# A change to a kernel

A Trainium2 kernel in raw Bass. Each change is traced through the code before it is run; then its result is given, and at the end why.

## The inputs

From the reference program:

~~~python
D_MODEL = 1024
BATCH = 1
SEQ = 1024
DEPTH = 1
DEC_BATCH = 8
DEC_SEQ = 8
PAST_LEN = 1024
PAGE_SIZE = 128
N_META = 16
EPS = 1e-6
ROPE_THETA = 10000.0
MLA_HEADS = 8
Q_LORA = 256
KV_LORA = 128
NOPE_DIM = 64
ROPE_DIM = 32
V_DIM = 64
MLA_SCALE = 1.0 / math.sqrt(NOPE_DIM + ROPE_DIM)
Q_BLOCK = 128
RET_HEADS = 8
RET_DK = 64
RET_DV = 64
RET_CHUNK = 128
MIX_WIDTH = MLA_HEADS * V_DIM + RET_HEADS * RET_DV
IN_WIDTH = Q_LORA + KV_LORA + ROPE_DIM + 3 * RET_HEADS * RET_DK + RET_HEADS * RET_DV
PEER_HEADS = 8
N_KEYS = 128
N_EXPERTS = N_KEYS * N_KEYS
PEER_KEY_DIM = 128
PEER_TOPK = 16
PEER_BLOCK = 128
kernel_name = 'hymba_mla_retention_peer_step'
_drawn_inputs = setup_inputs
def setup_inputs(seed: int = 0) -> dict:
    key = jax.random.key(seed)
    ks = jax.random.split(key, 24)
    n_pages = PAST_LEN // PAGE_SIZE
    n_used = DEC_BATCH * n_pages
    n_pool = (n_used * 5) // 4
    nrm = lambda k, shp, sc: jax.random.normal(k, shp, jnp.float32) * sc
    gain = lambda k, n: 1.0 + 0.02 * jax.random.normal(k, (DEPTH, n), jnp.float32)
    page_table = jax.random.permutation(ks[5], n_pool)[:n_used].astype(jnp.int32).reshape(DEC_BATCH, n_pages)
    return {
        'x_prompt': nrm(ks[0], (BATCH, SEQ, D_MODEL), 1.0),
        'x_sample': nrm(ks[1], (DEC_BATCH, DEC_SEQ, D_MODEL), 1.0),
        'cache_ckv': nrm(ks[2], (DEPTH, n_pool, PAGE_SIZE, KV_LORA), 1.0),
        'cache_krope': nrm(ks[3], (DEPTH, n_pool, PAGE_SIZE, ROPE_DIM), 1.0),
        'state_ret': nrm(ks[4], (DEPTH, DEC_BATCH, RET_HEADS, RET_DK, RET_DV), 0.1),
        'page_table': page_table,
        'meta_tokens': nrm(ks[6], (N_META, D_MODEL), 1.0),
        'g_mix': gain(ks[7], D_MODEL),
        'w_in': nrm(ks[8], (DEPTH, D_MODEL, IN_WIDTH), D_MODEL ** -0.5),
        'g_q': gain(ks[9], Q_LORA),
        'w_uq': nrm(ks[10], (DEPTH, Q_LORA, MLA_HEADS, NOPE_DIM + ROPE_DIM), Q_LORA ** -0.5),
        'g_kv': gain(ks[11], KV_LORA),
        'w_uk': nrm(ks[12], (DEPTH, KV_LORA, MLA_HEADS, NOPE_DIM), KV_LORA ** -0.5),
        'w_uv': nrm(ks[13], (DEPTH, KV_LORA, MLA_HEADS, V_DIM), KV_LORA ** -0.5),
        'w_out': nrm(ks[14], (DEPTH, MIX_WIDTH, D_MODEL), MIX_WIDTH ** -0.5),
        'g_ffn': gain(ks[15], D_MODEL),
        'w_query': nrm(ks[16], (DEPTH, D_MODEL, PEER_HEADS * PEER_KEY_DIM), D_MODEL ** -0.5),
        'sub_keys': nrm(ks[17], (DEPTH, PEER_HEADS, 2, N_KEYS, PEER_KEY_DIM // 2), (PEER_KEY_DIM // 2) ** -0.5),
        'u_experts': nrm(ks[18], (DEPTH, N_EXPERTS, D_MODEL), D_MODEL ** -0.5),
        'v_experts': nrm(ks[19], (DEPTH, N_EXPERTS, D_MODEL), 0.5),
        'g_final': 1.0 + 0.02 * jax.random.normal(ks[20], (D_MODEL,), jnp.float32),
    }
def setup_inputs(seed=0):
    import zlib
    import numpy as np
    out = dict(_drawn_inputs(seed))
    spreads = {}
    factors = {'g_q': 5.784, 'g_final': 2.935}
    for name, (base, spread) in spreads.items():
        noise = np.random.default_rng([zlib.crc32(name.encode()), seed]).standard_normal(out[name].shape)
        drawn = base * np.exp(spread * noise) if base else spread * noise
        out[name] = __import__('jax').numpy.asarray(drawn.astype(out[name].dtype))
    for name, factor in factors.items():
        out[name] = (out[name] * factor).astype(out[name].dtype)
    return out
~~~

## The kernel

This version passes the check below. Parts that the changes do not touch are left out, as marked.

~~~python
from contextlib import ExitStack
import numpy as np
import concourse.bass as bass
from concourse import mybir
F32 = mybir.dt.float32
BF16 = mybir.dt.bfloat16
U32 = mybir.dt.uint32
U16 = mybir.dt.uint16
I32 = mybir.dt.int32
ACT = mybir.ActivationFunctionType
ALU = mybir.AluOpType
AX = mybir.AxisListType.X
P = 128
D = 1024
NCH = D // P
# ... lines 16 to 29 left out
TOPK = 16
# ... lines 31 to 33 left out
RN = 8
AUX = 2 * RN
NR = AUX + 7
# ... lines 37 to 45 left out
ITEMS = [
    [(0, 1), (1, 1), (1, 0)] + [(c, t) for c in range(2, NWC) for t in (1, 0) if t or c in KEPT] +
    [(0, 0), (0, 2), (1, 2), (2, 0), (2, 2)] + [(c, t) for c in range(3, NWC) for t in (0, 2) if t or c not in KEPT]]
ITEMS += [[(c, t) for c in range(NWC) for t in q] for q in PASSES[1:]]
PARKED = {}
for _n, _q in enumerate(ITEMS):
    for _c, _t in _q:
        if _t != 1 and not (_t == 0 and _c in KEPT):
            PARKED[_c, _t] = len(PARKED)
# ... lines 55 to 61 stand in the diff
def last_slot(t):
    return P * t - 1 if t <= NTILE else NSLOT - 1
def stage(st, t):
    n = len(ITEMS[t]) + 1 if st == "items" else PARTS[st]
    return [(st, t, k) for k in range(n)]
def mixed(a, b):
    out, j = [], 0
    for i, x in enumerate(a):
        out.append(x)
        while j * len(a) < (i + 1) * len(b):
            out.append(b[j])
            j += 1
    return out + b[j:]
def pieces(t):
    return 4 if t == 1 else 2
def plan():
    turns = [[] for _ in range(NSLOT + LAG + 4)]
    def spread(items, lo, hi):
        for i, x in enumerate(items):
# ... lines 81 to 95 stand in the diff
    spread(stage("items", 1), 26, 160)
    spread(prep(2), 190, 208)
    spread(stage("items", 2), 208, 4 * P + 28)
    for t in range(1, NTILE):
# ... lines 100 to 106 stand in the diff
        if t + 2 <= NTILE:
            spread(stage("lda", t + 2), at + 64, at + 65)
            spread(stage("kv", t + 2) + stage("q", t + 2), at + 96, at + 128)
    at = P * (NTILE - 2)
    spread(stage("lds", SMP), at + 62, at + 100)
    spread(stage("kv", SMP) + stage("q", SMP), at + 92, at + 104)
    spread(stage("atts", SMP) + stage("rets", SMP), at + 104, at + 182)
    at += P
    spread(top(NTILE, 1), at, at + 40)
    spread(tail(SMP), at + 54, at + 78)
    spread(top(SMP, 0) + top(SMP, 1), at + 78, at + 118)
    return first, turns
# ... lines 119 to 121 left out
    def to(self, k):
        while self.now < k:
            yield
def build(nc, A, marks):
    new_marks, totals = {}, {}
    ctx = ExitStack()
    with ctx:
        def sb(name, shape, dt=F32):
            return ctx.enter_context(nc.sbuf_tensor(name, shape, dt))
# ... lines 131 to 133 left out
        keysT = sb("keysT", [P, H, P])
# ... lines 135 to 151 left out
        T1 = sb("T1", [P, D])
        B1 = sb("B1", [P, D])
        PP = sb("PP", [P, 1152])
        scr = sb("scr", [P, 1152])
# ... lines 156 to 162 left out
        SC = sb("SC", [P, 2 * D])
# ... lines 164 to 185 left out
        R = sb("R", [P, NR, D])
        PS = ctx.enter_context(nc.psum_tensor("PS", [P, 8 * 512], F32))
        prd = nc.dram_tensor("prd", (SMP * P, IN_W), F32).ap()
        def bank(b, lo=0, hi=512):
            return PS[:, 512 * b + lo:512 * b + hi]
        Y = PS[:, 0:1024]
        two = lambda b: PS[:, 512 * b:512 * b + 1024]
# ... lines 193 to 198 left out
        gq = gcol[:, NCH:NCH + 2]
# ... lines 200 to 202 left out
        sst = R[:, AUX:AUX + 2, :].rearrange("p a (b c e) -> p (a b) c e", b=4, c=4)
        cachev = [R[:, AUX + 2, :], R[:, AUX + 3, :]]
        kcT = R[:, AUX + 4, :]
        kdb = R[:, AUX + 4, :]
        krcT = R[0:ROPE, AUX + 5, :]
        krc = [R[:, AUX + 6, 0:256], R[:, AUX + 6, 256:512]]
        latS = R[:, AUX + 6, 512:1024]
        pgt = stg[0:1, 0, 0:DEC_B * PAGES].bitcast(I32)
        def gffn_half(n):
# ... lines 212 to 219 stand in the diff
        def ckv_of(t):
            return ckvS[:] if t else best[:].rearrange("p h k -> p (h k)")
        def kr_of(t):
# ... lines 223 to 228 left out
        X_IN = {1: xb[:, 1, :], 0: SC[:, 0:D], 2: xb[:, 0, :]}
        X_N = {1: xb[:, 0, :], 0: SC[:, 0:D], 2: SC[:, D:2 * D]}
        X_T = {1: hb[:, 0, :], 0: R[:, 21, :], 2: R[:, 20, :]}
        def p_in(n, j):
            return R[:, AUX + 3 + j, :] if n else X_IN[PASSES[0][j]]
        def p_xn(n, j):
            return R[:, AUX + 3 + j, :] if n else X_N[PASSES[0][j]]
        def p_xT(n, j):
            return R[:, AUX + j, :] if n else X_T[PASSES[0][j]]
        def p_cols(c):
            return WCH * c, min(WCH * c + WCH, IN_W)
        def p_chunk(n, c):
            i = AUX + 3 + 2 * (c % 2) if n else 2 * c
            lo, hi = p_cols(c)
            return R[:, i:i + 2, :].rearrange("p a d -> p (a d)")[:, 0:NCH * (hi - lo)].rearrange("p (c n) -> p c n", c=NCH)
        def w_rows(c):
            lo, hi = p_cols(c)
            return A["t_win"][:, NCH * lo:NCH * hi].rearrange("p (c n) -> p c n", c=NCH)
        def p_turn(n, j, f):
            return bank(4) if n or j == 2 else bank(2 * j + f)
        def p_bank(n, i):
            return bank(4) if n else bank(i % 2)
        def w_bufs(t):
# ... lines 252 to 257 stand in the diff
             "trg0", "trg1", "ld_id", "early", "const", "ld_w", "kv_out", "ckvr", "y0", "y1", "st_in", "st_out", "late",
             "pg", "cv0", "cv1"]
        S = {n: ctx.enter_context(nc.semaphore(n + "_done" if n in ("dve", "act", "pe", "pool") else n)) for n in names}
        dve_done, act_done, pe_done, pool_done = S["dve"], S["act"], S["pe"], S["pool"]
# ... lines 262 to 264 left out
            def count(self, name=None, s=None, by=1):
                s = s or self.own
                totals[s] = totals.get(s, 0) + by
                if name is not None:
                    assert (s, name) not in new_marks, (s, name)
                    new_marks[(s, name)] = totals[s]
                return by
            def at(self, s, name):
                assert not marks or (s, name) in marks, (s, name)
                return marks.get((s, name), 1)
# ... lines 275 to 277 left out
        def run(steps, peer):
            live = {}
            def go(items):
                for st, t, k in items:
                    if st not in steps:
                        continue
                    if k == 0:
                        p = Part()
                        live[st, t] = (p, steps[st](p, t))
                    p, gen = live[st, t]
                    p.now = k
                    next(gen, None)
                    if k == len(stage(st, t)) - 1:
                        p.now = 10 ** 6
                        for _ in gen:
                            raise AssertionError((st, t))
            go(FIRST)
            for g, items in enumerate(TURNS):
                go(items)
                if peer is not None:
                    peer(g)
        block = ctx.enter_context(nc.Block())
        @block.sync
        def _(e):
            c = Counter("sp")
            def dma(out, in_, s, name):
                e.dma_start(out, in_).then_inc(S[s], c.count(name, s, 16))
# ... lines 305 to 331 left out
            def prep(p, nj):
# ... lines 333 to 337 left out
                if n:
                    if j == 0:
                        e.wait_ge(pe_done, c.at("pe", f"P{n - 1}_{len(ITEMS[n - 1]) - 1}"))
                    t = PASSES[n][j]
                    dma(p_in(n, j), x_rows[P * (t - 1):P * t, :], f"px{j}", f"x{n}_{j}")
            def items(p, n):
# ... lines 344 to 365 left out
            def kv(p, t):
                yield from p.to(2)
                e.wait_ge(dve_done, c.at("dve", f"kv{t}"))
# ... lines 369 to 385 left out
            def lda(p, t):
                yield from p.to(0)
                e.wait_ge(dve_done, c.at("dve", f"ret{t - 1}"))
# ... lines 389 to 393 left out
            def parked(t, k):
                if t == SMP and k in KEPT:
                    e.wait_ge(S["pr0st"], c.at("pr0st", "pr0"))
                else:
                    e.wait_ge(S[f"ps{PARKED[k, t % SMP] % 2}"], c.at(f"ps{PARKED[k, t % SMP] % 2}", f"{t % SMP}_{k}"))
            def ldb(p, t):
# ... lines 400 to 404 left out
            def lds(p, t):
                yield from lda(p, t)
                yield from ldb(p, t)
                e.wait_ge(pe_done, c.at("pe", f"P2_{len(ITEMS[2]) - 1}"))
# ... lines 409 to 416 left out
                e.wait_ge(dve_done, c.at("dve", f"nb{NTILE}_{H - 1}"))
                dma(mask16[:], A["c_new"], "late", "all")
                for k in range(2):
                    at = len(PARKED) - 1 - k
                    e.wait_ge(S[f"ps{at % 2}"], c.at(f"ps{at % 2}", f"{INTO[at][1]}_{INTO[at][0]}"))
                dma(pgt, A["page_table"].rearrange("(o b) g -> o (b g)", o=1), "pg", "pages")
                for b in range(2):
                    for f in range(4):
                        yield from p.to(19 + 4 * b + f)
                        if b == 0 and f == 0:
                            e.wait_ge(S["pg"], c.at("pg", "pages"))
# ... lines 428 to 438 left out
            def atts(p, t):
# ... lines 440 to 443 left out
            def rets(p, t):
# ... lines 445 to 450 left out
            def load_w(t, m, p):
                nb = w_bufs(t)
                which = "o" if m < NCH else "q"
                if m >= nb:
                    j = m - nb
                    at = f"used {'o' if j < NCH else 'q'}{t}_{j % NCH}"
                    e.wait_ge(pe_done, c.at("pe", at))
                elif t == 1:
                    e.wait_ge(pe_done, c.at("pe", f"P0_{ITEMS[0].index((1, 2))}"))
                elif t == 2:
                    e.wait_ge(S["pr0st"], c.at("pr0st", "pr0"))
                    e.wait_ge(pe_done, c.at("pe", "meta su"))
                else:
                    e.wait_ge(pe_done, c.at("pe", f"used q{t - 1}_{NCH - 1}"))
                w = A["w_out" if which == "o" else "w_query"].rearrange("o k n -> (o k) n")
                k = m % NCH
                dma(w_buf(t, m), w[k * P:(k + 1) * P, :], f"w{m % nb}", f"{which}{t}_{k}")
            def out(p, t):
                nb = w_bufs(t)
# ... lines 470 to 478 stand in the diff
                    yield from p.to(1 + m - nb - NCH)
                    load_w(t, m, p)
            def peer(g):
# ... lines 482 to 496 left out
            def load_x(t):
                if t > 2:
                    e.wait_ge(S[f"y{t % 2}"], c.at(f"y{t % 2}", f"y{t - 2}"))
                if t == SMP:
                    dma(xb[0:NSMP, t % 2, :], A["x_sample"].rearrange("b t d -> (b t) d"), f"xb{t % 2}", f"a{t}")
# ... lines 502 to 508 stand in the diff
        def _(e):
            c = Counter("pool")
            e.memset(SC[:, 0:D], 0.0).then_inc(pool_done, c.count("x cleared"))
# ... lines 512 to 516 left out
            def gather(dst, table, index, s, name):
                e.indirect_dma_start(dst, None, table, bass.IndirectOffsetOnAxis(ap=index, axis=0)).then_inc(
                    S[s], c.count(name, s, 16))
            def index(s):
                t = tile_of(s)
                return idxS[:, s - P * NTILE:s - P * NTILE + 1] if t == SMP else idx[:, t % 2, s % P:s % P + 1]
            def peer(s):
# ... lines 524 to 533 stand in the diff
                    e.wait_ge(dve_done, c.at("dve", "idxS"))
                elif t < SMP and s % P % (P // pieces(t)) == 0:
                    e.wait_ge(dve_done, c.at("dve", f"top{t}_{s % P * pieces(t) // P}"))
                gather(pair(s), A["t_uv"], index(s), f"uv{s % RN}", f"u{s}")
            run({}, peer)
        @block.tensor
        def _(e):
            c = Counter("pe")
            mm = e.matmul
            def transposes(src, n, dst, rows=P):
                for k in range(n):
                    m = e.transpose(dst(k), src(k), ident[0:rows, 0:rows])
                return m
            def prep(p, nj):
                n, j = nj // 4, nj % 4
                for f in range(2):
                    yield from p.to(2 + 2 * f)
                    if f == 0:
                        e.wait_ge(dve_done, c.at("dve", f"xn{n}_{j}"))
                        if n == 0 and j == 0:
                            e.wait_ge(S["ld_id"], c.at("ld_id", "gq"))
                        if n and j == 0:
                            e.wait_ge(act_done, c.at("act", f"P{n - 1}_{len(ITEMS[n - 1]) - 1}"))
# ... lines 557 to 562 left out
            def items(p, n):
                for i, (k, t) in enumerate(ITEMS[n]):
# ... lines 565 to 568 left out
                    e.wait_ge(S[wc], c.at(wc, f"P{n}_{k}"))
# ... lines 570 to 575 left out
                    for q in range(NCH):
                        m = mm(p_bank(n, i)[:, 0:hi - lo], p_xT(n, j)[:, P * q:P * q + P], w[:, q, :],
                               start=q == 0, stop=q == NCH - 1)
                    m.then_inc(pe_done, c.count(f"P{n}_{i}"))
            def kv(p, t):
                yield from p.to(3)
                e.wait_ge(dve_done, c.at("dve", f"kv{t}"))
# ... lines 583 to 589 stand in the diff
                    e.wait_ge(act_done, c.at("act", f"cqn{t}"))
                    e.transpose(bank(5, 2 * P, 3 * P), B1[:, 0:P], ident[:])
                    m = e.transpose(bank(5, 3 * P, 4 * P), B1[:, P:2 * P], ident[:])
                m.then_inc(pe_done, c.count(f"kvT{t}"))
            def meta(p, t):
                yield from p.to(2)
                e.wait_ge(dve_done, c.at("dve", "meta kd"))
                e.wait_ge(act_done, c.at("act", "kvT0"))
                for q in range(4):
                    m = mm(bank(5, P * q, P * q + P), ckvT[:, 144 + P * q:272 + P * q],
                           source(0, C_RV + P * q, C_RV + P * q + P), start=True, stop=True)
                m.then_inc(pe_done, c.count("meta su"))
            def q(p, t):
                yield from p.to(0)
                e.wait_ge(act_done, c.at("act", f"kvT{t}"))
                if t == 1:
                    e.wait_ge(S["ld_w"], c.at("ld_w", "w"))
                for n in range(2):
                    for k in range(2):
                        m = mm(bank(2 + n, 0, 384), T1[:, P * k:P * k + P], w_uq[:, k, 384 * n:384 * n + 384],
# ... lines 610 to 626 left out
            def att(p, t):
# ... lines 628 to 640 left out
                for h in range(H):
                    yield from p.to(4 * h)
                    if h == 0:
                        e.wait_ge(act_done, c.at("act", f"qlat{t}"))
                        e.wait_ge(S["ckvr"], c.at("ckvr", f"{t}"))
                    else:
                        e.wait_ge(dve_done, c.at("dve", f"nb{t}_{h - 1}"))
# ... lines 648 to 651 left out
                    m.then_inc(pe_done, c.count(f"S{t}_{h}"))
# ... lines 653 to 687 left out
            def ret(p, t):
# ... lines 689 to 705 left out
            def atts(p, t):
# ... lines 707 to 713 left out
                for b in range(DEC_B):
# ... lines 715 to 717 left out
                    else:
                        e.wait_ge(act_done, c.at("act", f"qlat{t}"))
                        e.wait_ge(S["ckvr"], c.at("ckvr", f"{t}"))
                    e.wait_ge(S[f"cv{b % 2}"], c.at(f"cv{b % 2}", f"k{b}7"))
# ... lines 722 to 735 left out
                    mm(at, qr, krT[:, DEC_T * b:DEC_T * b + DEC_T], start=False, stop=True).then_inc(
# ... lines 737 to 750 left out
            def rets(p, t):
# ... lines 752 to 763 left out
                e.wait_ge(S["st_in"], c.at("st_in", f"s1{DEC_B - 1}"))
# ... lines 765 to 780 left out
            def out(p, t):
                yield from p.to(0)
                e.wait_ge(dve_done, c.at("dve", f"ret{t}"))
# ... lines 784 to 789 left out
                for k in range(NCH):
# ... lines 791 to 795 left out
                    e.wait_ge(S[f"w{m % w_bufs(t)}"], c.at(f"w{m % w_bufs(t)}", f"o{t}_{k}"))
# ... lines 797 to 799 left out
                    m.then_inc(pe_done, c.count(f"used o{t}_{k}"))
            def norm2(p, t):
                yield from p.to(0)
                e.wait_ge(dve_done, c.at("dve", f"res{t}"))
                if t == 1:
                    e.wait_ge(S["const"], c.at("const", "all"))
# ... lines 806 to 813 left out
            def query(p, t):
                for k in range(NCH):
# ... lines 816 to 818 left out
                    m = k + NCH
                    w = w_buf(t, m)
                    e.wait_ge(S[f"w{m % w_bufs(t)}"], c.at(f"w{m % w_bufs(t)}", f"q{t}_{k}"))
                    for n in range(2):
                        m = mm(bank(2 + n), T1[:, P * k:P * k + P], w[:, 512 * n:512 * n + 512],
                               start=k == 0, stop=k == NCH - 1)
                    m.then_inc(pe_done, c.count(f"used q{t}_{k}"))
                yield from p.to(9)
                e.wait_ge(act_done, c.at("act", f"qq{t}"))
                transposes(lambda k: scr[:, P * k:P * k + P], H,
                           lambda k: two(5)[:, P * k:P * k + P]).then_inc(pe_done, c.count(f"qqT{t}"))
                yield from p.to(11)
                e.wait_ge(act_done, c.at("act", f"qqT{t}"))
                for h in range(H):
                    for s in range(2):
# ... lines 834 to 839 stand in the diff
                    return
                t = tile_of(s)
                begins = s == P * (t - 1)
                if begins and t > 1:
                    e.wait_ge(dve_done, c.at("dve", f"ysum{t - 1}"))
                if s == 0:
                    e.wait_ge(act_done, c.at("act", f"P0_{len(ITEMS[0]) - 1}"))
                e.wait_ge(act_done, c.at("act", f"d{s}"))
                for n in range(2):
                    m = mm(bank(n), diag[:, s % DR, :], pair(s)[:, D + 512 * n:D + 512 * n + 512],
# ... lines 850 to 856 stand in the diff
            act = e.activation
            def settle():
                e.wait_ge(act_done, c.here())
            def root(dst, ss, scale, name, eps=0):
                settle()
                act(dst, ss, ACT.Sqrt, bias=epsc[:, eps:eps + 1], scale=scale).then_inc(act_done, c.count(name))
            def prep(p, nj):
                n, j = nj // 4, nj % 4
                yield from p.to(0)
                e.wait_ge(S[f"px{j}"], c.at(f"px{j}", f"x{n}_{j}"))
                if n and j == 0:
                    e.wait_ge(pe_done, c.at("pe", f"P{n - 1}_{len(ITEMS[n - 1]) - 1}"))
# ... lines 869 to 872 left out
            def items(p, n):
                for i, (k, t) in enumerate(ITEMS[n]):
# ... lines 875 to 877 left out
                    if (k, t) in PARKED:
                        at = PARKED[k, t]
                        if at >= 2:
                            e.wait_ge(S[f"ps{at % 2}"], c.at(f"ps{at % 2}", f"{INTO[at - 2][1]}_{INTO[at - 2][0]}"))
# ... lines 882 to 884 left out
                    act(dst, p_bank(n, i)[:, 0:hi - lo], ACT.Copy).then_inc(act_done, c.count(f"P{n}_{i}"))
            def kv(p, t):
                yield from p.to(0)
                if t >= 2:
                    e.wait_ge(S["pr"], c.at("pr", f"{t}"))
# ... lines 890 to 898 left out
                e.wait_ge(dve_done, c.at("dve", f"kv{t}"))
                if t:
                    act(B1[:, 0:Q_LORA], pr[:, 0:Q_LORA], ACT.Copy, scale=small[:, 4:5]).then_inc(act_done, c.count(f"cqn{t}"))
# ... lines 902 to 905 left out
                elif t == SMP:
                    e.wait_ge(pe_done, c.at("pe", f"S{NTILE}_{H - 1}"))
# ... lines 908 to 910 left out
                act(ckvT[:, dst], bank(5, 0, P)[:, frm], ACT.Copy).then_inc(act_done, c.count())
                act(krT[:, dst], bank(5, P, 2 * P)[0:ROPE, frm], ACT.Copy).then_inc(act_done, c.count(f"kvT{t}" if t == 0 else None))
# ... lines 913 to 916 left out
            def q(p, t):
                yield from p.to(1)
                e.wait_ge(pe_done, c.at("pe", f"q{t}"))
                for n in range(2):
                    src = bank(2 + n, 0, 384).rearrange("p (h d) -> p h d", d=96)
                    act(scr[:, 256 * n:256 * n + 256].rearrange("p (h d) -> p h d", d=64), src[:, :, 0:64],
                        ACT.Copy).then_inc(act_done, c.count())
                    act(scr[:, 512 + 128 * n:640 + 128 * n].rearrange("p (h d) -> p h d", d=32), src[:, :, 64:96],
                        ACT.Copy).then_inc(act_done, c.count(f"qin{t}" if n else None))
                yield from p.to(3)
                e.wait_ge(pe_done, c.at("pe", f"qnT{t}"))
                act(PP[:, 0:512], bank(5), ACT.Copy).then_inc(act_done, c.count(f"qnT{t}"))
                yield from p.to(4)
                e.wait_ge(pe_done, c.at("pe", f"qrT{t}"))
                if t == SMP:
                    act(T1[0:ROPE, :].rearrange("p (t h) -> p h t", h=H),
                        two(6)[0:ROPE, :].rearrange("p (h t) -> p h t", h=H), ACT.Copy).then_inc(act_done, c.count())
                else:
                    act(T1[0:ROPE, :], two(6)[0:ROPE, :], ACT.Copy).then_inc(act_done, c.count())
# ... lines 936 to 938 left out
                act(dst, two(2).rearrange("p (s q t) -> p s q t", s=2, q=4), ACT.Copy).then_inc(act_done, c.count(f"qlat{t}"))
            def att(p, t):
                n = P * t + N_META
                def turned(h):
                    e.wait_ge(pe_done, c.at("pe", f"pT{t}_{h}"))
                    act(scr[:, 0:P * t], two(5)[:, 0:P * t], ACT.Copy).then_inc(act_done, c.count())
                    act(scr[0:N_META, D:D + P], bank(7, 256, 384)[0:N_META, :], ACT.Copy).then_inc(
                        act_done, c.count(f"pT{t}_{h}"))
                def latent(h):
                    e.wait_ge(pe_done, c.at("pe", f"lat{t}_{h}"))
                    act(latT[:], bank(7, 0, P), ACT.Copy).then_inc(act_done, c.count(f"latT{t}_{h}"))
# ... lines 950 to 956 left out
                for h in range(H + 1):
# ... lines 958 to 963 left out
                    if h < H:
                        e.wait_ge(dve_done, c.at("dve", f"nb{t}_{h}"))
# ... lines 966 to 971 left out
            def turned_r(t):
                e.wait_ge(pe_done, c.at("pe", f"rT{t}"))
                act(B1[:], two(6), ACT.Copy).then_inc(act_done, c.count(f"rT{t}"))
            def squares(t, n):
                e.wait_ge(dve_done, c.at("dve", f"o{t}"))
                act(PP[0:n, 0:512], scr[0:n, 0:512], ACT.Square).then_inc(act_done, c.count())
# ... lines 978 to 981 left out
            def ret(p, t):
# ... lines 983 to 988 left out
            def atts(p, t):
                def latent(b):
                    e.wait_ge(pe_done, c.at("pe", f"s lat{b}"))
                    act(latS.rearrange("p (h t) -> p h t", h=H)[:, :, DEC_T * b:DEC_T * b + DEC_T],
                        bank(7, 0, 64).rearrange("p (t h) -> p h t", h=H), ACT.Copy).then_inc(act_done, c.count(f"s lat{b}"))
                for b in range(DEC_B):
# ... lines 995 to 998 left out
                    act(kcT, two(5), ACT.Copy).then_inc(act_done, c.count(f"s kT{b}"))
                    yield from p.to(8 * b + 4)
                    e.wait_ge(dve_done, c.at("dve", f"s nb{b}"))
# ... lines 1002 to 1005 left out
                    act(scr[:, 0:512], bank(5), ACT.Copy).then_inc(act_done, c.count())
                    act(scr[0:DEC_T, 512:576], bank(6, 0, 64)[0:DEC_T, :], ACT.Copy).then_inc(act_done, c.count(f"s pT{b}"))
# ... lines 1008 to 1012 left out
                act(hb[0:64, t % 2, 0:512], bank(2)[0:64, :], ACT.Copy).then_inc(act_done, c.count("s mla"))
            def by_half(x):
                return x.rearrange("p (q s t) -> p s q t", q=4, s=2)
            def rets(p, t):
# ... lines 1017 to 1020 left out
                act(by_half(scr[0:64, 0:512]),
                    two(6)[0:64, :].rearrange("p (s x) -> p s x", s=2)[:, :, 0:256].rearrange("p s (q t) -> p s q t", q=4),
                    ACT.Copy).then_inc(act_done, c.count("crossT"))
# ... lines 1024 to 1027 left out
            def out(p, t):
                yield from p.to(1)
                e.wait_ge(pe_done, c.at("pe", f"catT{t}"))
                if t == SMP:
                    act(T1[:].rearrange("p (k r t) -> p k r t", k=NCH, r=2),
                        two(5).rearrange("p (k t) -> p k t", k=NCH)[:, :, 0:NSMP].unsqueeze(2).to_broadcast([P, NCH, 2, NSMP]),
                        ACT.Copy).then_inc(act_done, c.count(f"catT{t}"))
                else:
                    act(T1[:], two(5), ACT.Copy).then_inc(act_done, c.count(f"catT{t}"))
            def norm2(p, t):
                yield from p.to(0)
                e.wait_ge(dve_done, c.at("dve", f"res{t}"))
                act(scr[:, 0:D], xb[:, t % 2, :], ACT.Square, accum_out=small[:, 24:25]).then_inc(act_done, c.count())
# ... lines 1041 to 1043 left out
                act(T1[:], two(5), ACT.Copy).then_inc(act_done, c.count(f"hT{t}"))
            def query(p, t):
                yield from p.to(8)
                e.wait_ge(pe_done, c.at("pe", f"used q{t}_{NCH - 1}"))
                act(scr[:, 0:D], two(2), ACT.Copy).then_inc(act_done, c.count(f"qq{t}"))
                yield from p.to(10)
                e.wait_ge(pe_done, c.at("pe", f"qqT{t}"))
                act(B1[:], two(5), ACT.Copy).then_inc(act_done, c.count(f"qqT{t}"))
                yield from p.to(12)
                e.wait_ge(pe_done, c.at("pe", f"sc{t}"))
                if t > 1:
                    e.wait_ge(dve_done, c.at("dve", f"top{t - 1}_{pieces(t - 1) - 1}"))
                for s in range(2):
# ... lines 1057 to 1062 stand in the diff
                yield from p.to(14)
                e.wait_ge(dve_done, c.at("dve", f"gd{t}_{piece}"))
                v = gd[:, nh * piece:nh * piece + nh, :]
                act(v, v, ACT.Exp).then_inc(act_done, c.count(f"gd{t}_{piece}"))
            def peer(g):
                v = g - 1
                if 0 <= v < NSLOT:
# ... lines 1070 to 1073 left out
                    act(wv[:, k:k + 1], gate_of(v), ACT.Copy, scale=acts[:, k:k + 1]).then_inc(act_done, c.count())
# ... lines 1075 to 1078 left out
                    act(diag[:, v % DR, :], m[:], ACT.Copy, scale=wv[:, k:k + 1]).then_inc(act_done, c.count(f"d{v}"))
                for t in range(1, SMP + 1):
                    if g == last_slot(t) + LAG + 1:
                        e.wait_ge(dve_done, c.at("dve", f"ysum{t}"))
# ... lines 1083 to 1089 stand in the diff
            tt, ts, stt, red = e.tensor_tensor, e.tensor_scalar, e.scalar_tensor_tensor, e.tensor_reduce
            def settle():
                e.wait_ge(dve_done, c.here())
            def invert(x, name=None):
# ... lines 1094 to 1114 left out
            def prep(p, nj):
# ... lines 1116 to 1129 left out
            def kv(p, t):
                yield from p.to(1)
                if t == 0:
                    e.wait_ge(S["early"], c.at("early", "gkv"))
                if t > 1:
                    e.wait_ge(S["kv_out"], c.at("kv_out", f"stored{t - 1}"))
                    e.wait_ge(S["ckvr"], c.at("ckvr", f"{t - 1}"))
                    e.wait_ge(pe_done, c.at("pe", f"kvT{t - 1}"))
                e.wait_ge(S[f"trg{t % 2}"], c.at(f"trg{t % 2}", f"t{t}"))
# ... lines 1139 to 1148 left out
            def meta(p, t):
                yield from p.to(0)
                e.wait_ge(S["const"], c.at("const", "all"))
                e.wait_ge(act_done, c.at("act", f"P0_{ITEMS[0].index((KEPT[-1], 0))}"))
# ... lines 1153 to 1156 left out
                tt(hv(ckvT[:, 144:656]), hv(ckvR[:, 256:768]), hb3(kdm[:]), ALU.mult).then_inc(dve_done, c.count("meta kd"))
                yield from p.to(3)
                e.wait_ge(pe_done, c.at("pe", "meta su"))
# ... lines 1160 to 1167 left out
            def att(p, t):
                n = P * t + N_META
                for h in range(H):
                    yield from p.to(4 * h + 1)
                    e.wait_ge(pe_done, c.at("pe", f"S{t}_{h}"))
# ... lines 1173 to 1176 left out
                    ts(small[:, 21:22], small[:, 20:21], -SCALE, None, ALU.mult).then_inc(dve_done, c.count(f"nb{t}_{h}"))
# ... lines 1178 to 1180 left out
            def rotate_r(p, t):
                yield from p.to(0)
                e.wait_ge(pe_done, c.at("pe", f"lat{t}_{H - 1}" if t < SMP else "s mla"))
                if t > 1:
                    e.wait_ge(S["prb"], c.at("prb", f"{t}"))
# ... lines 1186 to 1189 left out
            def decayed(t):
                settle()
                tt(hv(scr[:, 512:1024]), hv(pr[:, C_RK:C_RK + 512]), hb3(kdecc), ALU.mult).then_inc(dve_done, c.count(f"kd{t}"))
# ... lines 1193 to 1198 left out
            def crossed(t, n):
                e.wait_ge(pe_done, c.at("pe", f"cross{t}"))
                for a in range(2):
                    src = bank(6 + a, 0, 256)[0:n, :].rearrange("p (q e) -> p q e", q=4)
                    f = crossc[0:n, :].rearrange("p (q s) -> p s q", s=2)[:, a, :].unsqueeze(2).to_broadcast([n, 4, 64])
                    tt(by_half(scr[0:n, 0:512])[:, a, :, :], src, f, ALU.mult).then_inc(dve_done, c.count())
            def summed(t, n):
                e.wait_ge(pe_done, c.at("pe", f"o1{t}"))
                settle()
                tt(scr[0:n, 0:512], bank(2)[0:n, :], scr[0:n, 0:512], ALU.add).then_inc(dve_done, c.count(f"o{t}"))
# ... lines 1209 to 1213 left out
            def gated(t, n):
# ... lines 1215 to 1217 left out
                tt(hv(scr[0:n, 0:512]), hv(scr[0:n, 0:512]), hb3(small[:, 8:16], n), ALU.mult).then_inc(dve_done, c.count())
# ... lines 1219 to 1221 left out
                tt(hb[0:n, t % 2, 512:1024], scr[0:n, 0:512], PP[0:n, 512:1024], ALU.mult).then_inc(dve_done, c.count(f"ret{t}"))
            def ret(p, t):
# ... lines 1224 to 1241 left out
            def atts(p, t):
                for b in range(DEC_B):
# ... lines 1244 to 1247 left out
                    if b == 0:
                        e.wait_ge(S["late"], c.at("late", "all"))
                    e.wait_ge(pe_done, c.at("pe", f"s S{b}"))
# ... lines 1251 to 1254 left out
                    ts(small[0:64, 21:22], small[0:64, 20:21], -SCALE, None, ALU.mult).then_inc(dve_done, c.count(f"s nb{b}"))
# ... lines 1256 to 1260 left out
            def rets(p, t):
# ... lines 1262 to 1297 left out
            def out(p, t):
                yield from p.to(10)
                e.wait_ge(pe_done, c.at("pe", f"used o{t}_{NCH - 1}"))
                if t > 2:
                    e.wait_ge(S[f"xb{t % 2}"], c.at(f"xb{t % 2}", f"x{t}"))
                tt(xb[:, t % 2, :], two(2), xb[:, t % 2, :], ALU.add).then_inc(dve_done, c.count(f"res{t}"))
            def norm2(p, t):
# ... lines 1305 to 1311 left out
            def top(p, k):
                t, piece = k // 4, k % 4
# ... lines 1314 to 1333 left out
                def top16(which, src, value, index, at):
                    for f in range(2):
# ... lines 1336 to 1343 left out
                            e.max_index(index[:, l, a:b], value[:, l, a:b], src(l)).then_inc(dve_done, c.count())
                        if f == 0:
                            yield from p.to(at + 2)
# ... lines 1347 to 1353 stand in the diff
                e.tensor_copy(fval[:, 2 * lo:2 * lo + 2 * nh, :], ival[:, 2 * lo:2 * lo + 2 * nh, :]).then_inc(dve_done, c.count())
                settle()
                ts(pair(fval[:])[:, :, 0, :], pair(fval[:])[:, :, 0, :], 128.0, None, ALU.mult).then_inc(dve_done, c.count())
# ... lines 1357 to 1364 left out
                tt(gd[:, hs, :], best[:, hs, :], best[:, hs, 0:1].to_broadcast([P, nh, TOPK]), ALU.subtract).then_inc(
                    dve_done, c.count(f"gd{t}_{piece}"))
                e.tensor_copy(bposf[:, hs, :], bpos[:, hs, :]).then_inc(dve_done, c.count())
                for i, h in enumerate(heads):
# ... lines 1369 to 1379 left out
                cols = slice(TOPK * lo, TOPK * (lo + nh))
                e.tensor_copy(idx[:, t % 2, cols], ef[:, hs, :].rearrange("p h k -> p (h k)")).then_inc(
                    dve_done, c.count(f"top{t}_{piece}"))
                e.wait_ge(act_done, c.at("act", f"gd{t}_{piece}"))
# ... lines 1384 to 1390 left out
                if t == SMP:
                    settle()
                    r = slice(64 * piece, 64 * piece + 64)
                    e.tensor_copy(gateS[r, :], gate[r, t % 2, cols]).then_inc(dve_done, c.count())
                    e.tensor_copy(idxS[r, :], idx[r, t % 2, cols]).then_inc(dve_done, c.count("idxS" if piece else None))
            def peer(g):
# ... lines 1397 to 1406 left out
                if g < NSLOT:
                    e.wait_ge(S[f"uv{g % RN}"], c.at(f"uv{g % RN}", f"u{g}"))
# ... lines 1409 to 1446 left out
        one = np.zeros((P, 9))
# ... lines 1448 to 1457 left out
    for row in range(NSMP):
# ... lines 1459 to 1497 left out
~~~

## The check

Each version is built for the chip and then run in the instruction-level simulator with its race detector on. The run must end, and the outputs must be finite and agree with the reference within bounds. A version can fail by a data race, a semaphore race, a deadlock, NaN or inf, wrong values, a read of memory that it has not written, or a refusal by the build. The simulator fills memory that was never written with NaN and refuses most reads of bytes that still belong to an earlier tile.

## Change 1, to the kernel above

~~~diff
--- before.py
+++ after.py
@@ -55,7 +55,7 @@
 INTO = {}
 for (_c, _t), _k in PARKED.items():
     INTO[_k] = (_c, _t)
-PARTS = dict(prep=6, kv=5, q=6, att=37, ret=12, out=11, norm2=4, query=13, top=20, meta=4, atts=68, rets=21, lda=1, ldb=1,
+PARTS = dict(prep=6, kv=5, q=6, att=37, ret=12, out=11, norm2=4, query=13, quart=6, top=20, meta=4, atts=68, rets=21, lda=1, ldb=1,
              lds=27)
 def tile_of(s):
     return min(s // P, NTILE) + 1
@@ -81,15 +81,16 @@
             turns[lo + i * (hi - lo) // len(items)].append(x)
     top = lambda t, piece: stage("top", 4 * t + piece)
     prep = lambda n: [x for j in range(len(PASSES[n])) for x in stage("prep", 4 * n + j)]
-    tail = lambda t: stage("out", t) + stage("norm2", t) + stage("query", t)
+    tail = lambda t: stage("out", t) + stage("norm2", t) + (stage("query", t) if t > 1 else stage("quart", 0))
     it = stage("items", 0)
-    first = mixed(stage("prep", 0), stage("prep", 1)) + it[0:4]
+    first = stage("prep", 0) + it[0:2] + stage("prep", 1) + it[2:4]
     first += stage("kv", 0) + stage("kv", 1) + stage("q", 1) + mixed(stage("att", 1), stage("prep", 2) + it[4:17])
     first += stage("meta", 0) + mixed(stage("ret", 1), it[17:21])
     first += tail(1)[0:10] + it[21:22] + tail(1)[10:]
-    first += stage("lda", 2) + mixed(top(1, 0), it[22:27])
-    spread(it[27:], 0, 4)
-    spread(stage("kv", 2) + stage("q", 2), 0, 8)
+    first += stage("lda", 2) + mixed(top(1, 0), it[22:26] + stage("quart", 1))
+    spread(it[26:], 0, 4)
+    spread(stage("quart", 2) + stage("quart", 3), 3, 9)
+    spread(stage("kv", 2) + stage("q", 2), 9, 17)
     for piece in range(1, 4):
         spread(top(1, piece), 20 * piece - 20, 20 * piece)
     spread(prep(1), 12, 26)
@@ -100,7 +101,7 @@
         at = P * (t - 1)
         if t > 1:
             spread(top(t, 1), at, at + 40)
-        spread(stage("att", t + 1) + stage("ret", t + 1), at + (5 if t > 1 else 9), at + 60)
+        spread(stage("att", t + 1) + stage("ret", t + 1), at + (5 if t > 1 else 17), at + 60)
         spread(stage("ldb", t + 1), at + 36 if t > 1 else 8, at + 37)
         spread(tail(t + 1), at + 60, at + 90)
         spread(top(t + 1, 0), at + 90, at + 118)
@@ -212,8 +213,10 @@
             return krg[32 * n + 32:32 * n + 33, 0:512]
         def ones(n):
             return krg[32 * n + 32:32 * n + 33, 512:512 + P]
+        def home(s):
+            return (s + 2) % RN
         def pair(s):
-            return R[:, 2 * (s % RN):2 * (s % RN) + 2, :].rearrange("p a d -> p (a d)")
+            return R[:, 2 * home(s):2 * home(s) + 2, :].rearrange("p a d -> p (a d)")
         def gate_of(s):
             t = tile_of(s)
             return gateS[:, s - P * NTILE:s - P * NTILE + 1] if t == SMP else gate[:, t % 2, s % P:s % P + 1]
@@ -252,6 +255,9 @@
             return 4 if t == 1 else 2
         def w_buf(t, m):
             return R[:, m % 4, :] if t == 1 else wring[:, m % 2, :]
+        def w_quarter(j):
+            i = 2 * (j % 2)
+            return R[:, i:i + 2, :].rearrange("p a d -> p (a d)").rearrange("p (c n) -> p c n", c=NCH)
         names = ["dve", "act", "pe", "pool"] + [f"uv{i}" for i in range(RN)] + \
             ["w0", "w1", "w2", "w3", "px0", "px1", "px2"] + [f"wc{i}" for i in range(NWC)] + ["ps0", "ps1", "pr", "prb", "pr0st",
              "xb0", "xb1",
@@ -470,9 +476,22 @@
                 yield from p.to(0)
                 for m in range(nb):
                     load_w(t, m, p)
-                for m in range(nb, NCH + nb):
+                for m in range(nb, NCH + (nb if t > 1 else 0)):
                     yield from p.to(3 + m - nb)
                     load_w(t, m, p)
+                if t == 1:
+                    yield from p.to(7)
+                    load_quarter(0)
+                    yield from p.to(9)
+                    load_quarter(1)
+            def load_quarter(j):
+                e.wait_ge(pe_done, c.at("pe", f"used q1_{j - 2}" if j >= 2 else f"used o1_{5 + 2 * j}"))
+                w = A["w_query"].rearrange("o (c p) n -> p (o c) n", p=P)
+                dma(w_quarter(j), w[:, :, 256 * j:256 * j + 256], f"w{2 * (j % 2)}", f"q1_{j}")
+            def quart(p, j):
+                if j < 2:
+                    yield from p.to(1)
+                    load_quarter(j + 2)
             def query(p, t):
                 nb = w_bufs(t)
                 for m in range(NCH + nb, 2 * NCH):
@@ -502,7 +521,8 @@
                     dma(xb[NSMP:P, t % 2, :], A["x_sample"].rearrange("b t d -> (b t) d"), f"xb{t % 2}", f"x{t}")
                 else:
                     dma(xb[:, t % 2, :], x_rows[P * (t - 1):P * t, :], f"xb{t % 2}", f"x{t}")
-            run(dict(prep=prep, items=items, kv=kv, lda=lda, ldb=ldb, lds=lds, atts=atts, rets=rets, out=out, query=query), peer)
+            run(dict(prep=prep, items=items, kv=kv, lda=lda, ldb=ldb, lds=lds, atts=atts, rets=rets, out=out, query=query, quart=quart),
+                peer)
             for s in ("kv_out", "y0", "y1", "st_out"):
                 e.wait_ge(S[s], totals[s])
         @block.gpsimd
@@ -524,10 +544,10 @@
                 if s >= NSLOT:
                     return
                 t = tile_of(s)
-                if s == 0:
-                    e.wait_ge(pe_done, c.at("pe", f"used q1_{NCH - 1}"))
-                if s < RN:
-                    e.wait_ge(pe_done, c.at("pe", f"P0_{max(i for i, x in enumerate(ITEMS[0]) if x[0] == s)}"))
+                if s < RN and home(s) < 2:
+                    e.wait_ge(pe_done, c.at("pe", f"used q1_{home(s) + 2}"))
+                elif s < RN:
+                    e.wait_ge(pe_done, c.at("pe", f"P0_{max(i for i, x in enumerate(ITEMS[0]) if x[0] == home(s))}"))
                 else:
                     e.wait_ge(pe_done, c.at("pe", f"v{s - RN}"))
                 if s == P * NTILE:
@@ -583,7 +603,7 @@
                 if t == 1:
                     e.wait_ge(act_done, c.at("act", "kvT0"))
                 if t >= 2:
-                    e.wait_ge(act_done, c.at("act", f"sc{t - 1}"))
+                    e.wait_ge(act_done, c.at("act", f"sc{t - 1}" if t > 2 else "sc1_3"))
                 e.transpose(bank(5, 0, P), ckv_of(t), ident[:])
                 m = e.transpose(bank(5, P, 2 * P)[0:ROPE, :], kr_of(t), ident[:])
                 if t:
@@ -834,6 +854,29 @@
                         m = mm(two(2 + 3 * s)[:, P * h:P * h + P], B1[64 * s:64 * s + 64, P * h:P * h + P],
                                keysT[64 * s:64 * s + 64, h, :], start=True, stop=True)
                 m.then_inc(pe_done, c.count(f"sc{t}"))
+            def quart(p, j):
+                yield from p.to(0)
+                if j == 0:
+                    e.wait_ge(act_done, c.at("act", "hT1"))
+                if j >= 2:
+                    e.wait_ge(act_done, c.at("act", f"qq1_{j - 2}"))
+                e.wait_ge(S[f"w{2 * (j % 2)}"], c.at(f"w{2 * (j % 2)}", f"q1_{j}"))
+                for k in range(NCH):
+                    m = mm(bank(2 + j % 2, 0, 256), T1[:, P * k:P * k + P], w_quarter(j)[:, k, :],
+                           start=k == 0, stop=k == NCH - 1)
+                m.then_inc(pe_done, c.count(f"used q1_{j}"))
+                yield from p.to(2)
+                e.wait_ge(act_done, c.at("act", f"qq1_{j}"))
+                transposes(lambda i: scr[:, 256 * j + P * i:256 * j + P * i + P], 2,
+                           lambda i: bank(7, P * i, P * i + P)).then_inc(pe_done, c.count(f"qqT1_{j}"))
+                yield from p.to(4)
+                e.wait_ge(act_done, c.at("act", f"qqT1_{j}"))
+                for i in range(2):
+                    h = 2 * j + i
+                    for f in range(2):
+                        m = mm(bank(5 + f, P * i, P * i + P), B1[64 * f:64 * f + 64, P * h:P * h + P],
+                               keysT[64 * f:64 * f + 64, h, :], start=True, stop=True)
+                m.then_inc(pe_done, c.count(f"sc1_{j}"))
             def peer(g):
                 s = g - LAG
                 if not 0 <= s < NSLOT:
@@ -850,7 +893,7 @@
                            start=begins, stop=s == last_slot(t), skip_group_check=True)
                 m.then_inc(pe_done, c.count(f"v{s}"))
             run(dict(prep=prep, items=items, kv=kv, meta=meta, q=q, att=att, ret=ret, atts=atts, rets=rets, out=out, norm2=norm2,
-                     query=query), peer)
+                     query=query, quart=quart), peer)
         @block.scalar
         def _(e):
             c = Counter("act")
@@ -1057,6 +1100,20 @@
                     act(SC[:].rearrange("p (h s x) -> p s h x", h=H, s=2)[:, s, :, :],
                         two(2 + 3 * s).rearrange("p (h x) -> p h x", h=H), ACT.Copy).then_inc(
                             act_done, c.count(f"sc{t}" if s else None))
+            def quart(p, j):
+                cols = slice(256 * j, 256 * j + 256)
+                yield from p.to(1)
+                e.wait_ge(pe_done, c.at("pe", f"used q1_{j}"))
+                act(scr[:, cols], bank(2 + j % 2, 0, 256), ACT.Copy).then_inc(act_done, c.count(f"qq1_{j}"))
+                yield from p.to(3)
+                e.wait_ge(pe_done, c.at("pe", f"qqT1_{j}"))
+                act(B1[:, cols], bank(7, 0, 256), ACT.Copy).then_inc(act_done, c.count(f"qqT1_{j}"))
+                yield from p.to(5)
+                e.wait_ge(pe_done, c.at("pe", f"sc1_{j}"))
+                for f in range(2):
+                    act(SC[:, 512 * j:512 * j + 512].rearrange("p (h s x) -> p s h x", h=2, s=2)[:, f, :, :],
+                        bank(5 + f, 0, 256).rearrange("p (h x) -> p h x", h=2), ACT.Copy).then_inc(
+                            act_done, c.count(f"sc1_{j}" if f else None))
             def top(p, k):
                 t, piece = k // 4, k % 4
                 nh = H // pieces(t)
@@ -1083,7 +1140,7 @@
                         act(hb[:, t % 2, :], xb[:, t % 2, :], ACT.Square, accum_out=peerv[:, 0:1]).then_inc(act_done, c.count())
                         root(peerv[:, 1:2], peerv[:, 0:1], 1.0 / D, f"ysq{t}")
             run(dict(prep=prep, items=items, kv=kv, q=q, att=att, ret=ret, atts=atts, rets=rets, out=out, norm2=norm2, query=query,
-                     top=top), peer)
+                     quart=quart, top=top), peer)
         @block.vector
         def _(e):
             c = Counter("dve")
@@ -1347,7 +1404,7 @@
                             settle()
                             for l in which:
                                 e.match_replace(src(l), value[:, l, a:b], src(l), NEG).then_inc(dve_done, c.count())
-                e.wait_ge(act_done, c.at("act", f"sc{t}"))
+                e.wait_ge(act_done, c.at("act", f"sc{t}" if t > 1 else f"sc1_{piece}"))
                 yield from top16(lists, score, val, ival, 0)
                 yield from p.to(5)
                 settle()
~~~

### Trace

1. Hunks in order.
 - `PARTS` gains `quart=6`.
 - `tail(1)` ends in quart 0 instead of query; `first` puts items 0 and 1 before prep 1; quart 1 is mixed with top(1,0); quarts 2 and 3 take turns 3 to 8; kv(2)+q(2) move to 9..17 and att(2) to 17.
 - `home(s)=(s+2)%RN` moves the gather slots in R.
 - `w_quarter(j)` is R[0:2] or R[2:4], on w0 and w2.
 - Sync: out(1) stops at o weights and issues quarters 0 and 1; `quart` issues 2 and 3.
 - Pool: new first-lap waits. PE kv(2): waits `sc1_3`.
 - PE and ACT `quart`: banks 2/3, 7, 5, 6; scr, B1, SC. DVE top: waits `sc1_{piece}`.

2. Prologue order. IN_WIDTH is 2464. A chunk is two R rows, 2048/8 = 256 columns, so there are 10 chunks and 30 items. Items 0 and 1 are (0,1) and (1,1), reading only tile 1's transposed x; (1,0), the first needing prep 1, is item 2 and comes after it. Prep 0 uses banks 0,1 by `bank(2 * j + f)`, prep 1 uses 2,3, items use `i % 2`. So prep 1 and the early items never meet in a bank. The item's wait for xT is left out; prep 2 already sits between items.

3. Weight ring. o weights m=0..7 go to R[m%4] on w0..w3. The new range ends at m=7, issued at parts 3..6. Quarter 0 fills R[0:2], last read by o4 and o5; its wait is `used o1_5`. Quarter 1 fills R[2:4], last read by o6 and o7; `used o1_7`. Quarter 2 waits `used q1_0`, quarter 3 `used q1_1`. Matmuls complete in program order, so each reader has finished before its overwrite.

4. Do w0 increments mix? Its sequence is o1_0, o1_4, q1_0, q1_2, each DMA issued after PE consumed the previous value. The next is o2_0 in out(2), turn 60 on, whose printed waits are `pr0st` and `meta su`, neither covering q1_2. Sync's turns 26..60 hold items(1); its lines are left out, but its chunks rotate through two buffers and its results are parked from ACT, both following PE work placed after quart 3. No shown line leaves the older wait open to that late DMA.

5. Sync stalls. At out part 9 sync waits `used o1_7`. PE needs o1_7's weight, issued at part 6, and at most item 21 before it. ACT's copy of item 21 needs a parked store two places back, whose item precedes item 20. Quart 0's load needs `used q1_0`, which needs quarter 0 and hT1; both precede it. Quart 1's load needs `used q1_1`, which needs quarter 1, issued earlier. No arrow returns to a later sync instruction.

6. Quart on PE, j=0: `hT1` implies the out sum left banks 2,3 and hT left 5,6. It fills bank 2, columns 0:256, with eight accumulating matmuls, [128,128] by [128,256]. ACT copies to scr[0:256]; two transposes fill bank 7; ACT fills B1[0:256]; scores go to bank 5 (f=0) and bank 6 (f=1). The two row tiles use different banks, as the Trainium skill's PSUM page demands.

7. j=1 uses bank 3. j=2 returns to bank 2 after `qq1_0`, j=3 to bank 3 after `qq1_1`. Is bank 7 free when j=2 transposes? PE waits `qq1_2`; ScalarE is strict FIFO and the count for `qqT1_1` is earlier, so that read has ended. Banks 5,6 at j: PE waits `qqT1_j`, counted after `sc1_{j-1}`. Closed by the same counter.

8. Values. `"o (c p) n -> p (o c) n"` puts row 128c+p on partition p at chunk c, matching T1's column block c; both sides of the DMA are [128,8,256]. Head h=2j+i sits at B1[:,128h], written from bank 7 column 128i. SC for two heads spans 512j..512j+512 as (h s x); f selects s. Piece j of top has nh=2 heads, exactly that span, and waits `sc1_j`. DVE's in-place `match_replace` on one piece touches other columns than ACT's next quarter.

9. Lifetimes. T1 must hold hT1 until `used q1_3`. The next visible writers belong to kv(2)/q(2), turns 9 on, behind PE's kv(2) transposes. B1[0:256] is rewritten by cqn2 in ACT after quart 3's part 5 waited `sc1_3`. PE kv(2) writes bank 5 after `act sc1_3`, whose count covers f=0's read too. top's scratch is left out; earlier its pieces ran beside kv(2) and q(2), which write these buffers.

10. Turns. Twelve parts over 3..9: quart 2 at 3,4,5 and quart 3 at 6,7,8. DVE peer(6) needs u6, which needs `used q1_2`, PE turn 3. peer(7) needs u7, hence `used q1_3`, PE turn 6. It waits `qq1_1` and quarter 3, both from the prologue. PE's own peers before that concern s ≤ 5, not slots 6 or 7. No cycle.

11. Gather slots. s=0..5 take homes 2..7 (R rows 4..15), waiting for the last item of chunk `home(s)`. s=6 takes home 0, rows 0,1, last read by quarter 2; `home+2` = 2. s=7 takes home 1, quarter 3. s=8 reuses home 2 after `v0`, and `pair` uses the same formula everywhere. The uv semaphores stay s % 8, so slot and semaphore still recur together.

12. Does the removed `used q1_7` wait matter? Rows 4..15 never hold w_query data, so s=0..5 do not need it. Names `sc1` and `used q1_7` have no printed reader left: load_w(3) uses q2_7, kv(3) uses sc2, ACT's t>1 branch uses top marks.

13. ldb(2) at turn 8 now precedes kv(2) in sync. Its body is left out, yet `lds` runs lda then ldb before kv(SMP), so ldb does not depend on its own tile's kv. Items(0) ends at turn 3, before it.

14. Generators: stage quart yields 0..5, PE stops at 4, ACT at 5, sync at 1, and none trips the `AssertionError`. Sync's j ≥ 2 still gives an empty generator. No SBUF grows.

15. Weighing. No printed line shows a fault. The riskiest new access is the gather of s=6 and 7 into rows that just held w_query quarters, closed by `used q1_{home(s) + 2}`. What remains is hidden waits (item xT, other users of removed names). The expected result is a pass.

Verdict before the run: it passes the check (chance of passing: 83 in 100).

### Result

The version passed the check. It also gave the right result on a Trainium2 chip.

## Why change 1 passed

A near version failed with a data race:

~~~text
PsumBankConflict: PSUM bank conflict (core 0): PE WRITE(PS) and the earlier PE WRITE(PS) both use PSUM bank 5, partitions 0-31, and nothing orders them: the earlier instruction is PE instruction #371 and engine PE is only synchronized with PE instructions through #370. PSUM collision: two Tensor Engine matmuls from different row tiles (stationary operands at SBUF partitions 0 and 64, tiling mode 64x128) write the same PSUM bank quadrant (partitions 0-127 and 0-127) without ordering. The PE array runs different row tiles of one tiling mode concurrently; on trn2 this is NRT error 1004 (PSUM_COLLISION) at 4 or more fp32 columns per matmul and silently wrong sums at 1-2 columns.
[cut]
~~~

From that version to this one:

~~~diff
--- before.py
+++ after.py
@@ -875,6 +875,5 @@
                     h = 2 * j + i
                     for f in range(2):
-                        at = P * (2 * i + f)
-                        m = mm(bank(5 + j % 2, at, at + P), B1[64 * f:64 * f + 64, P * h:P * h + P],
+                        m = mm(bank(5 + f, P * i, P * i + P), B1[64 * f:64 * f + 64, P * h:P * h + P],
                                keysT[64 * f:64 * f + 64, h, :], start=True, stop=True)
                 m.then_inc(pe_done, c.count(f"sc1_{j}"))
@@ -1112,5 +1111,8 @@
                 yield from p.to(5)
                 e.wait_ge(pe_done, c.at("pe", f"sc1_{j}"))
-                act(SC[:, 512 * j:512 * j + 512], bank(5 + j % 2), ACT.Copy).then_inc(act_done, c.count(f"sc1_{j}"))
+                for f in range(2):
+                    act(SC[:, 512 * j:512 * j + 512].rearrange("p (h s x) -> p s h x", h=2, s=2)[:, f, :, :],
+                        bank(5 + f, 0, 256).rearrange("p (h x) -> p h x", h=2), ACT.Copy).then_inc(
+                            act_done, c.count(f"sc1_{j}" if f else None))
             def top(p, k):
                 t, piece = k // 4, k % 4
~~~

The tightest place is the new PE `quart`. Each half-key matmul takes `B1[64 * f:64 * f + 64, ...]` and `keysT[64 * f:64 * f + 64, h, :]`, so f=0 and f=1 are row tiles at partitions 0 and 64. `m = mm(bank(5 + f, P * i, P * i + P), ...)` sends every f=0 product to bank 5 and every f=1 product to bank 6, for all j.

The near version wrote `bank(5 + j % 2, at, at + P)` with `at = P * (2 * i + f)`. Disjoint columns, but both row tiles in one bank with no wait between them. The message names PE against PE on bank 5 with stationary operands at partitions 0 and 64; bank 5 means an even j, likely j=0. The ACT hunk only makes the copies follow the new layout.

The rule is in the message and in the skill's PSUM page: different row tiles may not write one bank × quadrant concurrently, and two TensorE writes get no protection from disjoint columns. The passing kernel's `query` kept them apart with `two(2 + 3 * s)`: banks 2,3 for one half and 5,6 for the other. The near version's chip behaviour was not run.

Reuse of banks 5 and 6 by the next quarter is ordered, since PE waits for `qqT1_{j}`, which ACT issues after `sc1_{j-1}`.

The trace in hindsight. The forecast was right. Step 6 decided it: "The two row tiles use different banks", the very property the near version lacked; step 7 closed reuse across quarters. 

Step 15 ranked the gathers of s=6 and 7 as riskiest; the near run shows that the bank choice was at least as fragile.

Steps 2, 4, 5, 9 and 13 rested partly on left-out lines: the items' wait for the transposed x, what orders o2_0 after q1_2 on w0, sync's item work, top's scratch, and the body of `ldb`. For this version the checker's pass settles these in its model; the separate chip run gave the right result.

To carry over. When a change splits or repacks matmuls whose operands start at partitions 0 and 64, list the PSUM bank of each row tile: disjoint columns of one bank are not enough without ordering between them.
